# A change to a kernel

A Trainium2 kernel in raw Bass. Each change is traced through the code before it is run; then its result is given, and at the end why.

## The inputs

From the reference program:

~~~python
D_MODEL = 1024
BATCH = 1
SEQ = 512
DEPTH = 2
DEC_BATCH = 8
DEC_SEQ = 4
PAST_LEN = 1024
PAGE_SIZE = 128
W_CONV = D_MODEL // 4
W_POOL = D_MODEL // 4
W_ATTN = D_MODEL - W_CONV - W_POOL
N_HEADS = 8
HEAD_DIM = W_ATTN // N_HEADS
CONV_WIDTH = 3
POOL_WINDOWS = (2, 4, 8, 16)
POOL_GROUP = W_POOL // len(POOL_WINDOWS)
POOL_PREV = max(POOL_WINDOWS) - 1
IDX_HEADS = 8
IDX_DIM = 64
TOPK_MAX = 256
NUM_BUCKETS = 32
MAX_DISTANCE = 128
D_FF = ((8 * D_MODEL // 3 + 127) // 128) * 128
Q_BLOCK = 128
EPS = 1e-6
SPLITS = (W_CONV, W_CONV, W_CONV, W_POOL, W_ATTN, W_ATTN, W_ATTN, IDX_HEADS * IDX_DIM, IDX_DIM, IDX_HEADS)
D_IN = sum(SPLITS)
kernel_name = "hymba_conv_pool_dsa_macaron_step"
_drawn_inputs = setup_inputs
def setup_inputs(seed: int = 0) -> dict:
    key = jax.random.key(seed)
    ks = jax.random.split(key, 32)
    n_pages = PAST_LEN // PAGE_SIZE
    n_used = DEC_BATCH * n_pages
    n_phys = n_used + max(1, n_used // 4)
    f32 = jnp.float32
    def nrm(k, shape, scale=1.0):
        return jax.random.normal(k, shape, f32) * scale
    def gain(k, shape):
        return 1.0 + 0.01 * jax.random.normal(k, shape, f32)
    page_table = jax.random.permutation(ks[7], n_phys)[:n_used].reshape(DEC_BATCH, n_pages).astype(jnp.int32)
    return {
        'x_prompt': nrm(ks[0], (BATCH, SEQ, D_MODEL)),
        'x_sample': nrm(ks[1], (DEC_BATCH, DEC_SEQ, D_MODEL)),
        'cache_k': nrm(ks[2], (DEPTH, n_phys, PAGE_SIZE, N_HEADS, HEAD_DIM)),
        'cache_v': nrm(ks[3], (DEPTH, n_phys, PAGE_SIZE, N_HEADS, HEAD_DIM)),
        'cache_kidx': nrm(ks[4], (DEPTH, n_phys, PAGE_SIZE, IDX_DIM)),
        'state_conv': nrm(ks[5], (DEPTH, DEC_BATCH, CONV_WIDTH - 1, W_CONV)),
        'state_pool': nrm(ks[6], (DEPTH, DEC_BATCH, POOL_PREV, W_POOL)),
        'page_table': page_table,
        'norm_ffn1': gain(ks[8], (DEPTH, D_MODEL)),
        'ffn1_gate': nrm(ks[9], (DEPTH, D_MODEL, D_FF), D_MODEL ** -0.5),
        'ffn1_up': nrm(ks[10], (DEPTH, D_MODEL, D_FF), D_MODEL ** -0.5),
        'ffn1_down': nrm(ks[11], (DEPTH, D_FF, D_MODEL), D_FF ** -0.5),
        'norm_mix': gain(ks[12], (DEPTH, D_MODEL)),
        'w_in': nrm(ks[13], (DEPTH, D_MODEL, D_IN), D_MODEL ** -0.5),
        'conv_w': nrm(ks[14], (DEPTH, CONV_WIDTH, W_CONV), 0.5),
        'pool_w': nrm(ks[15], (DEPTH, len(POOL_WINDOWS), POOL_GROUP, POOL_GROUP), POOL_GROUP ** -0.5),
        'pool_scale': gain(ks[16], (DEPTH, W_POOL)),
        'w_o': nrm(ks[17], (DEPTH, D_MODEL, D_MODEL), D_MODEL ** -0.5),
        'norm_ffn2': gain(ks[18], (DEPTH, D_MODEL)),
        'ffn2_gate': nrm(ks[19], (DEPTH, D_MODEL, D_FF), D_MODEL ** -0.5),
        'ffn2_up': nrm(ks[20], (DEPTH, D_MODEL, D_FF), D_MODEL ** -0.5),
        'ffn2_down': nrm(ks[21], (DEPTH, D_FF, D_MODEL), D_FF ** -0.5),
        'rel_bias': nrm(ks[22], (NUM_BUCKETS, N_HEADS), 0.5),
        'norm_final': gain(ks[23], (D_MODEL,)),
    }
def setup_inputs(seed=0):
    import zlib
    import numpy as np
    out = dict(_drawn_inputs(seed))
    spreads = {}
    factors = {'norm_ffn1': 4.194,
     'norm_mix': 2.67,
     'pool_scale': 8.0,
     'norm_ffn2': 8.0,
     'norm_final': 5.796}
    for name, (base, spread) in spreads.items():
        noise = np.random.default_rng([zlib.crc32(name.encode()), seed]).standard_normal(out[name].shape)
        drawn = base * np.exp(spread * noise) if base else spread * noise
        out[name] = __import__('jax').numpy.asarray(drawn.astype(out[name].dtype))
    for name, factor in factors.items():
        out[name] = (out[name] * factor).astype(out[name].dtype)
    return out
~~~

## The kernel

This version passes the check below. Parts that the changes do not touch are left out, as marked.

~~~python
from contextlib import ExitStack
import numpy as np
import concourse.bass as bass
from concourse import mybir
F32 = mybir.dt.float32
F32R = mybir.dt.float32r
I32 = mybir.dt.int32
ACT = mybir.ActivationFunctionType
ALU = mybir.AluOpType
ds = bass.ds
P = 128
D, SEQ, DEPTH, DB, DT, PAST, PAGE = 1024, 512, 2, 8, 4, 1024, 128
DFF, NH, HD, IH, ID = 2816, 8, 64, 8, 64
WC, WP, WA = 256, 256, 512
# ... lines 15 to 25 left out
QB = SEQ // P
# ... lines 27 to 140 left out
S_IN = 2 + 5 * DEPTH
WT_OPS = 19
def trunk(nc, a):
    ctx = ExitStack()
    with ctx:
        sem_n = [0]
        def sem(name):
            sem_n[0] += 1
            return ctx.enter_context(nc.semaphore(name))
# ... lines 150 to 197 left out
        kn_stage = at("kn_stage", [P, 4, WA], r_whi)
        kn_last = at("kn_last", [DB * DT, WA], r_whi + 8192)
# ... lines 200 to 218 left out
        vn = at("vn", [P, 5, WA], r_vn)
# ... lines 220 to 227 left out
        vecs = at("vecs", [P, DEPTH * 32 + 8], region((DEPTH * 32 + 8) * 4))
# ... lines 229 to 234 left out
        cut = at("cut", [64, 4], region(32))
# ... lines 236 to 239 left out
        relx = at("relx", [32, DT, P], r_cz + 2048)
        epsb = at("epsb", [P, 1], region(32))
        pt_sb = at("pt_sb", [1, DB * NPG], region(DB * NPG * 4), I32)
        vrows = at("vrows", [P, P], r_cz + 4096)
        srow = at("srow", [P, 2, WC], r_vn + 4096)
        r_stage = r_cat + 4 * TOK * 4 + 4096
        tail_st = at("tail_st", [47, 2, P], r_stage + 1280)
        conv_st = at("conv_st", [6 * DB, 2, 2 * P], r_stage + 2304)
        ki_st = at("ki_st", [P, 5, ID], r_stage)
        cat_hi = lambda c: h_lo[:, c, :] if c < 4 else h_hi[:, c, :]
        cat_lo = lambda c: h_lo[:, c + 4, :] if c < 4 else h_hi[:, c - 4, :]
        C = lambda name, rows=P, n=None, off=0: cst[0:rows, CO[name] + off:CO[name] + off + (n or _CW[name])]
        ident = C('ident')
        halves = lambda ap: ap.rearrange("p (a b) -> p a b", a=2)
        WOFF = {1: 0, 2: 2 * P, 3: 5 * P}
        ps = ctx.enter_context(nc.psum_tensor("ps", [P, 8, 512], F32))
        pair = lambda p, rows=P, n=HT: ps[0:rows, 2 * p:2 * p + 2, 0:n]
        gain = lambda l, ph, c: vecs[:, l * 32 + 8 * ph + c:l * 32 + 8 * ph + c + 1]
        lvec = lambda l, off: vecs[:, l * 32 + off:l * 32 + off + 1]
        loaded = [sem(f"raw_loaded{r}") for r in range(RAW_SLOTS)]
        units_hi = sem("units_hi")
        units_split = sem("units_split")
        tiles = sem("tiles")
        x_updates = sem("x_updates")
        sq_done, ssum_done = sem("sq_done"), sem("ssum_done")
        sum_mm, root_done, rms_done = sem("square_sum_mm"), sem("rms_root_done"), sem("rms_done")
        final_mm, final_root, final_rms = sem("final_sum_mm"), sem("final_root_done"), sem("final_rms_done")
        gr_done, up_done = sem("gate_scaled_done"), sem("up_scaled_done")
        normed_done, hhi_done, h_ready = sem("normed_done"), sem("hhi_done"), sem("h_ready")
        gained = sem("gained")
        h_odd = sem("h_odd_ready")
        silu_done, gu_done = sem("silu_done"), sem("gu_done")
        acthi_done, act_ready = sem("acthi_done"), sem("act_ready")
        s_ident, s_cst = sem("identity_loaded"), sem("constants_loaded")
        s_in, s_rel, s_oh, s_scr = sem("start_loads"), sem("rel_bias_loaded"), sem("onehots_loaded"), sem("bias_scratch")
        s_xrow = [sem(f"xrow{t}") for t in range(5)]
        zeroed, relx_done, tp_done = sem("zeroed"), sem("relx_done"), sem("tp_done")
        vecs_done, st_loaded, pw_loaded, st_done = sem("vecs_done"), sem("st_loaded"), sem("pw_loaded"), sem("st_done")
        z_done, wt_done, relu_done, iacc_done = sem("z_done"), sem("wt_done"), sem("relu_done"), sem("iacc_done")
        kidx_loaded = sem("kidx_loaded")
        kit_done, score_mm, srelu_done, sc_done = sem("kit_done"), sem("score_mm"), sem("srelu_done"), sem("sc_done")
        topk, masks_done, swapped = sem("topk_steps"), sem("masks_done"), sem("best_swapped")
        pool_chain = sem("pool_chain")
        ucx_done, d_done, qz_done = sem("ucx_done"), sem("d_done"), sem("qz_done")
        tail_done, pm_done, kin_done = sem("tail_done"), sem("pm_done"), sem("kin_done")
        kn_done, vn_done = sem("k_natural_done"), sem("v_natural_done")
        k_loaded = [sem(f"k_loaded{n}") for n in range(4)]
        v_loaded = [sem(f"v_loaded{n}") for n in range(6)]
        ring_act, ring_dve = sem("ring_emptied_act"), sem("ring_emptied_dve")
        logit_mm = sem("logit_mm")
        slog_done, sexp_done, snorm_done = sem("slog_done"), sem("sexp_done"), sem("snorm_done")
        sout_mm = sem("sout_mm")
        own_done = sem("own_done")
        strip_loaded = sem("strip_loaded")
# ... lines 294 to 300 stand in the diff
        def hold(eng, who, s, v):
            eng.wait_ge(s, v)
            eng.sem_inc(passed[who], 1)
        def unit0(l, ph):
            return l * U_LAYER + (0, U_FFN, U_FFN + U_MIX)[ph]
        def tile0(l, ph):
            return l * T_LAYER + T_START + (0, T_FFN, T_FFN + T_MIX)[ph]
        def x0(l, ph):
            return l * X_LAYER + X_START + (0, 8 * FB, 8 * FB + 8, X_LAYER)[ph]
        def T(l, name):
            return tile0(l, 1) + MIX_NO[name] + 1
        def norm_no(l, ph):
            return l * 3 + ph
        def raw_loads(l, ph, i, c):
            twice = 16 if c % 3 < 2 else 0
            before = (0, U_FFN, U_FFN + U_MIX)[ph] // 3
            return l * (16 * (U_LAYER // 3) + twice) + 32 * i + 16 * (before + c // 3 + 1) + (twice if ph else 0)
        TAIL = SEQ - 15
        NEWROWS = DB * DT
        rows_of = lambda t: P if t < 4 else NEWROWS
        CONV_TAPS, POOL_SC = 24, 30
        block = ctx.enter_context(nc.Block())
        @block.sync
        def _(sp):
            def load(l, ph, i, c, dst, src):
                hold(sp, "sp", units_split, unit0(l, ph) + 6 * i + c + 1)
                sp.dma_start(dst, src).then_inc(loaded[c % 3], 16)
            def k_rows(c):
                return raw[:, c % 3, :].rearrange("p (k n) -> p k n", k=KC)
            def index_pages(l, b, pgs):
                for pg in pgs:
                    page = sp.value_load(pt_sb[0:1, ds(b * NPG + pg, 1)], min_val=0, max_val=last_page)
                    sp.dma_start(kipages[:, pg, ds(b, 1), :].rearrange("p o d -> p (o d)"), a['cache_kidx'][l, page, :, :]).then_inc(kidx_loaded, 16)
            def ffn(l, f):
                ph = 2 * f
                gate, up = (a[f'ffn{f + 1}_{n}'].rearrange("l (k p) f -> l p k f", p=P) for n in ('gate', 'up'))
                down = a[f'ffn{f + 1}_down']
                def gate_up(i, j, c0):
                    for n, w in enumerate((gate, gate, up, up)):
                        load(l, ph, j, c0 + n, k_rows(c0 + n), w[l, :, :, ds(i * 256 + P * (n % 2), P)])
                def down_rows(i, j, c0):
                    for m in range(2):
                        load(l, ph, j, c0 + m, raw[:, (c0 + m) % 3, :], down[l, ds(i * 256 + m * P, P), :])
                gate_up(0, 0, 0)
                if f == 0:
                    with sp.Fori(0, DB) as j:
                        gate_up(j + 1, j, 4)
                        hold(sp, "sp", tiles, tile0(l, 0) + 1)
                        index_pages(l, j, range(0, NPG // 2))
                        if l == 0:
                            hold(sp, "sp", tp_done, 3)
                            sp.dma_start(a['scratch'][:, ds(16 * j, 16), :], tp_sb[:, :].unsqueeze(1).to_broadcast([NH, 16, NTP])).then_inc(s_scr, 16)
                        down_rows(j, j, 8)
                        index_pages(l, j, range(NPG // 2, NPG))
                with sp.Fori(0 if f else DB, FB - 1) as j:
                    gate_up(j + 1, j, 4)
                    down_rows(j, j, 8)
                down_rows(FB - 1, 0, U_FFN - 2)
            def x_rows(t):
                src = (a['x_prompt'][0, t * P:(t + 1) * P, :] if t < 4
                       else a['x_sample'].rearrange("b t d -> (b t) d"))
                sp.dma_start(yst[0:rows_of(t), t, :], src).then_inc(s_xrow[t], 16)
            sp.dma_start(cst[:, 0:P], a['consts'][:, 0:P]).then_inc(s_ident, 16)
            for t in range(5):
                x_rows(t)
            w_in = a['w_in'].rearrange("l (k p) f -> l p k f", p=P)
            w_o = a['w_o'].rearrange("l (k p) f -> l p k f", p=P)
            ck, cv = (a[n].rearrange("l n p h d -> l n p (h d)") for n in ('cache_k', 'cache_v'))
            last_page = a['cache_k'].shape[1] - 1
            first_col = dict(QI=C_QI, CG=C_CG, XIN=C_XIN, BG=C_BG, U=C_U, Q=C_Q, K=C_K, V=C_V)
            page_no = {}
            def pages(l, u, dst, src, s, keep=False):
                for q in range(4):
                    at_ = (4 * (u // NPG) + q) * NPG + u % NPG
                    page = page_no.pop(at_, None)
                    if page is None:
                        page = sp.value_load(pt_sb[0:1, at_:at_ + 1], min_val=0, max_val=last_page)
                    if keep:
                        page_no[at_] = page
                    sp.dma_start(dst[:, q, :], src[l, page, :, :]).then_inc(s, 16)
            for l in range(DEPTH):
                ffn(l, 0)
                if l == 0:
                    sp.dma_start(a['pool_sample'].rearrange("l b t c -> (l b) t c")[:, 0:11, :],
                                 a['state_pool'].rearrange("l b t c -> (l b) t c")[:, DT:15, :]).then_inc(out_small, 16)
                hold(sp, "sp", tiles, tile0(l, 0) + 1)
                sp.dma_start(srow[0:DB * 15, 0, :], a['state_pool'].rearrange("l b t c -> l (b t) c")[l, :, :]).then_inc(st_loaded, 16)
                sp.dma_start(srow[0:DB * 2, 1, :], a['state_conv'].rearrange("l b t c -> l (b t) c")[l, :, :]).then_inc(st_loaded, 16)
                for g in range(4):
                    r = 64 * (g % 2)
                    sp.dma_start(pw[r:r + 64, g // 2, r:r + 64], a['pool_w'][l, g, :, :]).then_inc(pw_loaded, 16)
                for c in range(4):
                    k0, s = 4 * (c % 2), raw[:, c % 3, 0:512].rearrange("p (k n) -> p k n", k=4)
                    if c < 2:
                        load(l, 1, 0, c, s[:, :, 0:ID], w_in[l, :, k0:k0 + 4, C_KI:C_KI + ID])
                        sp.dma_start(s[:, :, ID:2 * ID], w_in[l, :, k0:k0 + 4, C_KI:C_KI + ID]).then_inc(loaded[c % 3], 16)
                    else:
                        load(l, 1, 0, c, s, w_in[l, :, k0:k0 + 4, D_IN - P:D_IN])
                def z_unit(n):
                    f0 = first_col[Z_TILES[n][:-1]] + P * int(Z_TILES[n][-1])
                    load(l, 1, 0, n + 2, k_rows(n + 2), w_in[l, :, :, f0:f0 + P])
                for n in range(2, 6):
                    z_unit(n)
                for n in range(6, 26):
                    z_unit(n)
                    if n == 24:
                        hold(sp, "sp", topk, l * TOPK_STEPS + 157)
                        for e in range(2):
                            sp.dma_start(best[32 * e:32 * e + 32, 1, :], best[32 - 32 * e:64 - 32 * e, 0, :]).then_inc(swapped, 16)
                def keys(u):
                    hold(sp, "sp", tiles, T(l, f'K{u - 4}_3' if u >= 4 else ('U1', 'V1', 'V3', 'V3')[u]))
                    pages(l, u, kp[KSLOT[u]], ck, k_loaded[KSLOT[u]], keep=u in KEPT)
                for u in range(4):
                    keys(u)
                hold(sp, "sp", s_scr, 16 * DB)
                src = bass.AP(a['scratch'].tensor, P - 1, [[NTP - 1, P], [P * NTP, NH], [1, 2 * P]])
                sp.dma_start(strip[:, :, :], src).then_inc(strip_loaded, 16)
                hold(sp, "sp", kin_done, l * 2 + 2)
                sp.dma_start(a['kidx_prompt'].rearrange("l b (t p) d -> l p (b t) d", p=P)[l, :, :, :], ki_st[:, 0:4, :]).then_inc(out_small, 16)
# ... lines 420 to 427 stand in the diff
                    elif VSLOT[v] >= 2:
                        hold(sp, "sp", tiles, T(l, f'K{LAST_KEYS_IN[VSLOT[v]]}_3'))
                    pages(l, v, vp[VSLOT[v]], cv, v_loaded[VSLOT[v]])
                for u in range(4, 16):
                    keys(u)
                    if u >= VFIRST:
                        vals(u - VFIRST)
                for v in range(5, 16):
                    vals(v)
                    if v == 11:
                        hold(sp, "sp", tiles, T(l, 'PN1'))
                        for n in range(3):
                            load(l, 1, 0, 28 + n, k_rows(28 + n), w_o[l, :, :, n * P:(n + 1) * P])
                for n in range(3, 8):
                    load(l, 1, 0, 28 + n, k_rows(28 + n), w_o[l, :, :, n * P:(n + 1) * P])
                ffn(l, 1)
            for t in range(5):
                sp.wait_ge(y_done[t], 1)
                dst = (a['y_prompt'][0, t * P:(t + 1) * P, :] if t < 4 else a['y_sample'].rearrange("b t d -> (b t) d"))
# ... lines 447 to 454 stand in the diff
        def _(act):
            def hi(l, ph, i, c, n=1024, slot_free=None):
                if slot_free is not None:
                    act.wait_ge(tiles, slot_free)
                act.wait_ge(loaded[c % 3], raw_loads(l, ph, i, c))
                act.activation(w_hi[:, c % 6, 0:n], raw[:, c % 3, 0:n], ACT.Copy).then_inc(units_hi, 1)
            def square(k, c):
                if c >= 3:
                    act.wait_ge(ssum_done, k * (KC - 1) + c - 2)
                slot = 1 + c % 2 if c else 0
                act.activation(sq[:, slot, :], xT[:, c, :], ACT.Square).then_inc(sq_done, 1)
            def split_x(l, ph, xready):
                k = norm_no(l, ph)
                for c in range(KC):
                    act.wait_ge(x_updates, xready - (KC - 1 - c))
                    act.activation(h_hi[:, c, :], xT[:, c, :], ACT.Copy, scale=gain(l, ph, c)).then_inc(hhi_done, 1)
                    if c % 2:
                        act.activation(normed[:, c // 2, :], xT[:, c, :], ACT.Copy, scale=gain(l, ph, c)).then_inc(gained, 1)
                    square(k, c)
            def squares(k, xready):
                for c in range(KC):
                    act.wait_ge(x_updates, xready - (KC - 1 - c))
                    square(k, c)
            def final_x(xready):
                for c in range(KC):
                    act.wait_ge(x_updates, xready - (KC - 1 - c))
                    act.activation(yT[:, c, :], xT[:, c, :], ACT.Copy, scale=gain(DEPTH, 0, c)).then_inc(hhi_done, 1)
                    square(3 * DEPTH, c)
            def root(k, p):
                act.wait_ge(sum_mm, k + 1)
                act.activation(halves(rms[:, :]), pair(p), ACT.Sqrt, scale=1.0 / D, bias=epsb[:, 0:1]).then_inc(root_done, 1)
            def split_h(l, ph):
                for c in range(KC):
                    act.wait_ge(normed_done, l * KC + c + 1)
                    act.activation(h_hi[:, c, :], normed[:, c % 4, :], ACT.Copy, scale=gain(l, ph, c)).then_inc(hhi_done, 1)
                    if c % 2:
                        act.activation(normed[:, c % 4, :], normed[:, c % 4, :], ACT.Copy, scale=gain(l, ph, c)).then_inc(gained, 1)
            def ffn(l, f):
                ph = 2 * f
                t0, s0 = tile0(l, ph), (l * 2 + f) * 2 * FB
                def silu_of(i, m):
                    act.wait_ge(gr_done, s0 + 2 * i + m + 1)
                    act.activation(silu[:, m, :], silu[:, m, :], ACT.Silu).then_inc(silu_done, 1)
                def act_high(i, buf):
                    for m in range(2):
                        act.wait_ge(gu_done, s0 + 2 * i + m + 1)
                        act.activation(act_hi[:, buf, m, :], gated[:, m, :], ACT.Copy).then_inc(acthi_done, 1)
                root(norm_no(l, ph), 3)
                hi(l, ph, 0, 3)
                silu_of(0, 0)
                silu_of(0, 1)
                hi(l, ph, 0, 4)
                hi(l, ph, 0, 5)
                act_high(0, 0)
                def step(j, buf):
                    for c in range(6, 12):
                        hi(l, ph, j, c, slot_free=t0 + 12 * j + (-5, -4, 4, 4, 5, 6)[c - 6])
                        if c < 8:
                            silu_of(j + 1, c - 6)
                    act_high(j + 1, buf)
                with act.Fori(0, (FB - 1) // 2) as jj:
                    step(2 * jj, 1)
                    step(2 * jj + 1, 0)
            act.dma_start(rel_sb[:, :], a['rel_bias']).then_inc(s_rel, 16)
            for l in range(DEPTH):
                for n, v in enumerate(('norm_ffn1', 'norm_mix', 'norm_ffn2')):
                    act.dma_start(vrows[l * 32 + 8 * n:l * 32 + 8 * n + 8, :],
                                  a[v][l, :].rearrange("(c p) -> c p", p=P)).then_inc(s_in, 16)
                act.dma_start(vrows[l * 32 + 24:l * 32 + 30, :],
                              a['conv_w'][l, :, :].rearrange("j (c p) -> (j c) p", p=P)).then_inc(s_in, 16)
                act.dma_start(vrows[l * 32 + 30:l * 32 + 32, :],
                              a['pool_scale'][l, :].rearrange("(c p) -> c p", p=P)).then_inc(s_in, 16)
            act.dma_start(vrows[DEPTH * 32:DEPTH * 32 + 8, :],
                          a['norm_final'].rearrange("(c p) -> c p", p=P)).then_inc(s_in, 16)
            act.dma_start(pt_sb[0:1, :], a['page_table'].rearrange("(o b) n -> o (b n)", o=1)).then_inc(s_in, 16)
            act.dma_start(oh[:, :], a['onehots']).then_inc(s_oh, 16)
            act.dma_start(cst[:, P:NCONST], a['consts'][:, P:NCONST]).then_inc(s_cst, 16)
            act.wait_ge(vecs_done, 1)
            act.wait_ge(x_updates, X_START)
            for c in range(KC):
                act.activation(h_hi[:, c, :], xT[:, c, :], ACT.Copy, scale=gain(0, 0, c)).then_inc(hhi_done, 1)
                if c in (1, 2):
                    hi(0, 0, 0, c - 1)
            hi(0, 0, 0, 2)
            act.wait_ge(tiles, 7)
            act.activation(far_sb[:, :], ps[0:NH, 4, 0:1], ACT.Copy, scale=-1.0).then_inc(tp_done, 1)
            act.wait_ge(tp_done, 2)
            act.activation(tp_sb[:, P - 1:NTP], ps[0:NH, 4, 0:NTN], ACT.Identity, bias=far_sb[:, 0:1]).then_inc(tp_done, 1)
            for c in range(KC):
                square(0, c)
            for l in range(DEPTH):
                ffn(l, 0)
                for c in range(3):
                    hi(l, 1, 0, c, 512, slot_free=tile0(l, 0) + 12 * (FB - 2) + (7, 8, 16)[c])
                squares(norm_no(l, 1), x0(l, 1))
                root(norm_no(l, 1), 2)
                def index_keys(r):
                    act.wait_ge(tiles, T(l, f'KIT{r}'))
                    if r == 3:
                        act.wait_ge(s_scr, 16 * DB)
                    act.activation(kidxT[r][:, 0:PAST].rearrange("p (a b) -> p a b", a=2), pair(r % 2, P, 512), ACT.Copy).then_inc(kit_done, 1)
                act.wait_ge(tiles, T(l, 'ST'))
                act.activation(states[:, :, :], ps[:, 6:8, 0:136], ACT.Copy).then_inc(st_done, 1)
                index_keys(0)
                index_keys(1)
                hi(l, 1, 0, 3, 512)
                split_h(l, 1)
                index_keys(2)
                index_keys(3)
                zdst = {'KI': ki[:, :], 'WI': wi[:, :]}
                zscale = {f'Q{c}': SCALE for c in range(4)}
                for c in range(4):
                    zdst |= {f'QI{c}': qi[:, c, :], f'Q{c}': qT[:, c, :], f'K{c}': kT[:, c, :], f'V{c}': v_sb[:, c, :]}
                for j in range(2):
                    zdst |= {n + str(j): cz[:, q, :] for q, n in enumerate(('CG', 'XIN', 'BG', 'U'))}
                def z(name):
                    act.wait_ge(tiles, T(l, name))
                    act.activation(halves(zdst[name]), pair(Z_PAIR[Z_NO[name]]), ACT.Copy, scale=zscale.get(name, 1.0)).then_inc(z_done, 1)
                def hi_m(c):
                    prev = c - 6
                    name = ('KI' if prev < 2 else Z_TILES[max(prev - 2, 1)] if prev < 28 else f'WO{prev - 28}')
                    hi(l, 1, 0, c, slot_free=T(l, name))
                def hi_o(c):
                    if c < 30:
                        act.wait_ge(sout_mm, l * 16 + 8)
                        hi(l, 1, 0, c)
                    elif c < 34:
                        act.wait_ge(sout_mm, l * 16 + (15, 16)[(c - 30) // 2])
                        hi(l, 1, 0, c)
                    else:
                        hi(l, 1, 0, c, slot_free=T(l, f'WO{c - 34}'))
                def z_with_hi(first, last, ahead=4):
                    for n in range(first, last):
                        if n + ahead < 6:
                            hi(l, 1, 0, n + ahead)
                        else:
                            hi_m(n + ahead)
                        z(Z_TILES[n])
                def prompt_relu(n):
                    L = (2 + n % 3) * P
                    act.wait_ge(tiles, T(l, f'IS{n}'))
                    if n >= 2:
                        act.wait_ge(iacc_done, l * 27 + 2 * (n - 1))
                    act.activation(prelu[:, n % 2, :, 0:L], pair(2 + n % 2, P, L), ACT.Relu, scale=ID ** -0.5).then_inc(relu_done, 1)
                def sample_relu(g):
                    act.wait_ge(score_mm, l * 2 + g + 1)
                    act.activation(srelu[:, g, :, :], ps[:, 0:3, 0:LT], ACT.Relu, scale=ID ** -0.5).then_inc(srelu_done, 1)
                z_with_hi(0, 4)
                for n in range(3):
                    prompt_relu(n)
                z_with_hi(4, 5)
                for n in range(3, 6):
                    prompt_relu(n)
                z_with_hi(5, 6)
                for n in range(6, 10):
                    prompt_relu(n)
                sample_relu(0)
# ... lines 612 to 616 left out
                for dst in (work_s, keep_s):
                    act.activation(dst[:, :].rearrange("p (a b) -> p a b", a=2), ps[0:64, 0:2, 0:LH // 2], ACT.Copy).then_inc(sc_done, 1)
# ... lines 619 to 641 left out
                for t in range(5):
                    act.wait_ge(tiles, T(l, f'NT{t}'))
                    act.activation(vn[0:rows_of(t), t, :], ps[0:rows_of(t), NT_BANK[t] + 1, :], ACT.Copy).then_inc(vn_done, 1)
                def from_ring(name, dst, n=512):
                    act.wait_ge(tiles, T(l, name))
                    act.activation(dst, ps[:, RING_BANKS[RING_NO[name] % NRB], 0:n], ACT.Copy).then_inc(ring_act, 1)
# ... lines 648 to 653 left out
                for s in range(STEPS):
                    t = TICK_AT.get(s, -1)
                    if s < KSTEPS:
                        for q in (0, 2, 3):
                            if q == 0 and s >= 2:
                                hold(act, "act", logit_mm, l * 16 + s - 1)
# ... lines 660 to 683 left out
                    if s in CAT_AT:
                        c = CAT_AT[s]
                        if c == 0:
                            hold(act, "act", logit_mm, (l + 1) * 16)
# ... lines 688 to 706 left out
                if l + 1 < DEPTH:
# ... lines 708 to 710 left out
            final_x(x0(DEPTH, 0))
# ... lines 712 to 715 left out
            for t in (0, 2, 4):
                act.wait_ge(tiles, T_START + DEPTH * T_LAYER + 1 + t)
                b0 = 2 * (t % 3)
                act.activation(yst[0:rows_of(t), t, :].rearrange("p (a b) -> p a b", a=2), ps[0:rows_of(t), b0:b0 + 2, :], ACT.Copy,
                               scale=rtok[0:rows_of(t), t:t + 1]).then_inc(y_done[t], 1)
        @block.gpsimd
        def _(pool):
# ... lines 723 to 744 left out
            for l in range(DEPTH):
# ... lines 746 to 789 left out
                    link(pool.memset(e[:, 0:15], 0.0))
                    link(pool.tensor_copy(ext_new[:, :, 0:15], new(states[:, j, 0:120], 15)))
                    link(pool.tensor_copy(e[:, 15:15 + SEQ], u[:, 0:SEQ]))
                    link(pool.tensor_copy(ext_new[:, :, 15:19], new(u[:, SEQ:TOK], DT)))
                    link(pool.tensor_tensor(s[:, 1:NPX], e[:, 1:NPX], e[:, 0:NPX - 1], ALU.add))
                def pool_diff(j):
                    u, (d, m, w) = cz[:, 3, :], pb
                    link(pool.tensor_scalar(m[:, 15:NPX], w[:, 15:NPX], cst[:, CO['rwin'] + j:CO['rwin'] + j + 1], None, ALU.mult))
                    link(pool.tensor_tensor(m[:, 15:31], w[:, 15:31], cst[:, CO['rcnt'] + 16 * j:CO['rcnt'] + 16 * j + 16], ALU.mult))
                    link(pool.tensor_tensor(d[:, 0:SEQ], m[:, 15:15 + SEQ], u[:, 0:SEQ], ALU.subtract))
                    pool.tensor_tensor(new(d[:, SEQ:TOK], DT), new(m[:, 15 + SEQ:NPX], 19)[:, :, 15:19], new(u[:, SEQ:TOK], DT), ALU.subtract).then_inc(d_done, 1)
                    hold(pool, "pool", d_done, l * 2 + j + 1)
                for c in range(14):
                    if c == 4:
                        low_odd(l, 1)
                    lo(l, 1, 0, c, 512 if c < 4 else 1024)
                conv_products(0)
                lo(l, 1, 0, 14)
                conv_sum(0, 0)
                lo(l, 1, 0, 15)
                conv_sum(0, 1)
                lo(l, 1, 0, 16)
                windows(0, 0)
                lo(l, 1, 0, 17)
                hold(pool, "pool", units_split, unit0(l, 1) + 18 + RAW_SLOTS)
                windows(0, 1)
                lo(l, 1, 0, 18)
                pool_diff(0)
                lo(l, 1, 0, 19)
                for c in range(20, 28):
                    lo(l, 1, 0, c)
                hold(pool, "pool", units_split, unit0(l, 1) + 28 + RAW_SLOTS)
                conv_products(1)
                hold(pool, "pool", z_done, l * 26 + 14)
                hold(pool, "pool", tiles, T(l, 'KIN'))
                link(pool.memset(qz[:, :, :, :], 0.0))
                for h in range(NH):
                    r = 64 * (h % 2)
                    ins = pool.tensor_copy(qz[r:r + 64, h // 2, :, DT * h:DT * (h + 1)], new(qT[r:r + 64, h // 2, SEQ:TOK], DT))
                    ins.then_inc(qz_done, 1)
                hold(pool, "pool", qz_done, (l + 1) * NH)
                hold(pool, "pool", tiles, T(l, 'PM0'))
                for part in range(2):
                    conv_sum(1, part)
                for part in range(2):
                    windows(1, part)
                pool_diff(1)
                hold(pool, "pool", tail_done, l * 6 + 6)
                pool.dma_start(a['pool_prompt'].rearrange("l b t (j c) -> l (b t) j c", c=P)[l, :, :, :], tail_st[0:15, :, :]).then_inc(out_tail, 16)
                for t in range(DT):
                    pool.dma_start(a['pool_sample'].rearrange("l b t (j c) -> l b t j c", c=P)[l, :, 11 + t, :, :],
                                 tail_st[15 + t:15 + t + 4 * DB - 3:4, :, :]).then_inc(out_tail, 16)
                for t in range(2):
# ... lines 843 to 857 stand in the diff
                ffn(l, 2)
        @block.vector
        def _(dve):
            def add_square(k, c):
                dve.wait_ge(sq_done, k * KC + c + 1)
                if c > 1:
                    dve.wait_ge(ssum_done, k * (KC - 1) + c - 1)
                dve.tensor_tensor(sq[:, 0, :], sq[:, 0, :], sq[:, 1 + c % 2, :], ALU.add).then_inc(ssum_done, 1)
            def recip(k):
                dve.wait_ge(root_done, k + 1)
                dve.reciprocal(rms[:, :], rms[:, :]).then_inc(rms_done, 1)
            def norm(l):
                k = norm_no(l, 1)
                recip(k)
                dve.wait_ge(rms_done, k + 1)
                for c in range(KC):
                    if c >= 4:
                        dve.wait_ge(h_odd if c % 2 else h_ready, k * (KC // 2) + c // 2 - 1)
                    dve.tensor_tensor(normed[:, c % 4, :], xT[:, c, :], rms[:, :], ALU.mult).then_inc(normed_done, 1)
                    if c % 2:
                        dve.wait_ge(hhi_done, k * KC + c)
                        dve.scalar_tensor_tensor(h_lo[:, c - 1, :], normed[:, (c - 1) % 4, :], gain(l, 1, c - 1), h_hi[:, c - 1, :].bitcast(F32),
                                                 ALU.mult, ALU.subtract).then_inc(h_ready, 1)
            def low_x(l, ph, c):
                dve.wait_ge(hhi_done, norm_no(l, ph) * KC + c + 1)
                dve.scalar_tensor_tensor(h_lo[:, c, :], xT[:, c, :], gain(l, ph, c), h_hi[:, c, :].bitcast(F32),
                                         ALU.mult, ALU.subtract).then_inc(h_ready, 1)
            def ffn(l, f):
                ph = 2 * f
                t0, s0, xb = tile0(l, ph), (l * 2 + f) * 2 * FB, x0(l, ph)
                nxt = (l, 1) if f == 0 else (l + 1, 0)
                recip(norm_no(l, ph))
                dve.wait_ge(rms_done, norm_no(l, ph) + 1)
                def gate_up(i, tile, again=True):
                    def up(m):
                        if again:
                            dve.wait_ge(act_ready, s0 + 2 * i + m - 1)
                        dve.wait_ge(tiles, tile + 2 + m)
                        dve.tensor_tensor(halves(gated[:, m, :]), pair(2 + m), halves(rms[:, :]), ALU.mult).then_inc(up_done, 1)
                        dve.wait_ge(silu_done, s0 + 2 * i + m + 1)
                        dve.wait_ge(up_done, s0 + 2 * i + m + 1)
                        dve.tensor_tensor(gated[:, m, :], gated[:, m, :], silu[:, m, :], ALU.mult).then_inc(gu_done, 1)
                    for m in range(2):
                        if again:
                            dve.wait_ge(gu_done, s0 + 2 * i + m - 1)
                        dve.wait_ge(tiles, tile + m)
                        dve.tensor_tensor(halves(silu[:, m, :]), pair(m), halves(rms[:, :]), ALU.mult).then_inc(gr_done, 1)
                    up(0)
                    up(1)
                def act_low(i, buf):
                    for m in range(2):
                        dve.wait_ge(acthi_done, s0 + 2 * i + m + 1)
                        dve.tensor_tensor(act_lo[:, buf, m, :], gated[:, m, :], act_hi[:, buf, m, :].bitcast(F32), ALU.subtract).then_inc(act_ready, 1)
# ... lines 911 to 924 left out
                for c in range(KC):
                    add_chunk(FB - 1, t0 + T_FFN - 7, c)
                    if nxt[1] == 0 and nxt[0] < DEPTH and c % 2:
# ... lines 928 to 939 left out
            for t in range(5):
                dve.wait_ge(tiles, t + 1 + t // 4)
                r = rows_of(t)
                if t == 4:
                    dve.tensor_copy(vecs[:, :], ps[:, 2, 0:DEPTH * 32 + 8]).then_inc(vecs_done, 1)
# ... lines 945 to 958 left out
            for l in range(DEPTH):
# ... lines 960 to 1002 left out
                for dst in (work_s, keep_s):
                    dve.memset(dst[0:32, PAST // 2:LH], TAKEN).then_inc(masks_done, 1)
                    new = dst[32:64, PAST // 2:LH]
# ... lines 1006 to 1015 left out
                rows = [work_p[:, WOFF[qb]:WOFF[qb] + (qb + 1) * P] for qb in range(1, QB)]
                for r in range(TOPK_P // 8):
                    at0 = l * TOPK_STEPS + 10 * r
                    first, second = best[:, 0, 16 * r:16 * r + 8], best[:, 0, 16 * r + 8:16 * r + 16]
                    largest(top8[:, 0, :], rows[0], at0 - 4)
                    largest(first, work_s[:, :], at0 - 1)
                    largest(top8[:, 1, :], rows[1], at0 - 2)
                    strike(work_s[:, :], first, at0 + 2)
                    largest(top8[:, 2, :], rows[2], at0)
                    strike(rows[0], top8[:, 0, :], at0 + 1)
                    largest(second, work_s[:, :], at0 + 4)
                    strike(rows[1], top8[:, 1, :], at0 + 3)
                    strike(work_s[:, :], second, at0 + 7)
                    strike(rows[2], top8[:, 2, :], at0 + 5)
# ... lines 1030 to 1057 left out
                for t in range(5):
                    dve.wait_ge(tiles, T(l, f'NT{t}'))
                    dve.tensor_copy(kn_stage[:, t, :] if t < 4 else kn_last[:, :], ps[0:rows_of(t), NT_BANK[t], :]).then_inc(kn_done, 1)
                def from_ring(name, dst, n=512, rows=P):
                    dve.wait_ge(tiles, T(l, name))
                    dve.tensor_copy(dst, ps[0:rows, RING_BANKS[RING_NO[name] % NRB], 0:n]).then_inc(ring_dve, 1)
                def s_half(g, hf):
                    hold(dve, "dve", logit_mm, l * 16 + 8 * g + 4 * hf + 4)
# ... lines 1066 to 1125 left out
                for s in range(STEPS):
# ... lines 1127 to 1131 left out
                    if s < KSTEPS:
                        if s >= 2:
                            dve.wait_ge(logit_mm, l * 16 + s - 1)
# ... lines 1135 to 1174 left out
            for t in (1, 3):
                dve.wait_ge(tiles, T_START + DEPTH * T_LAYER + 1 + t)
# ... lines 1177 to 1179 left out
        def _(pe):
# ... lines 1181 to 1254 left out
            for t in range(5):
                r = rows_of(t)
                if t == 4:
                    pe.wait_ge(s_in, 16 * S_IN)
                    pe.wait_ge(x_updates, 2)
                    nv = DEPTH * 32 + 8
# ... lines 1261 to 1274 left out
            for l in range(DEPTH):
# ... lines 1276 to 1398 left out
                for t in range(5):
                    r = rows_of(t)
# ... lines 1401 to 1415 left out
                for t in range(5):
                    r, bank = rows_of(t), NT_BANK[t]
                    if t == 3:
                        hold(pe, "pe", tail_done, l * 6 + 6)
                    if t == 4:
                        hold(pe, "pe", kn_done, l * 5 + 2)
                        hold(pe, "pe", vn_done, l * 5 + 2)
# ... lines 1423 to 1426 left out
                def ring_bank(name):
                    no = RING_NO[name]
                    if no < NRB:
                        hold(pe, "pe", (kn_done, kn_done, vn_done)[no], l * 5 + (3, 1, 1)[no])
# ... lines 1431 to 1442 left out
                def sample_logits(u):
                    g, pg = u // NPG, u % NPG
                    if u == 0:
                        hold(pe, "pe", qz_done, (l + 1) * NH)
                        hold(pe, "pe", masks_done, (l + 1) * MASK_OPS)
                        hold(pe, "pe", vn_done, l * 5 + 5)
# ... lines 1449 to 1460 left out
                    ins.then_inc(logit_mm, 1)
# ... lines 1462 to 1480 left out
                def values(v):
# ... lines 1482 to 1494 left out
                    if pg == NPG - 1:
                        for q in range(4):
                            mine = slice(32 * q, 32 * q + 32)
                            ins = pe.matmul(ps[mine, 2, :], pTn[g][:, mine], vn[0:NEWROWS, 4, :], start=False, stop=True)
# ... lines 1499 to 1522 left out
                def prompt_values(m):
# ... lines 1524 to 1527 left out
                    for e in range(2):
                        h = 2 * (m % 4) + e
                        for kb in range(QB_OF(m) + 1):
                            ins = pe.matmul(ps[64 * e:64 * e + 64, 7, 0:P], vn[:, kb, HD * h:HD * (h + 1)], pTp[:, e, P * kb:P * (kb + 1)],
                                            start=kb == 0, stop=kb == QB_OF(m))
                    ins.then_inc(tiles, 1)
                for s in range(STEPS):
# ... lines 1535 to 1541 left out
                    if s == 1:
                        hold(pe, "pe", kn_done, l * 5 + 4)
                        hold(pe, "pe", vn_done, l * 5 + 4)
# ... lines 1545 to 1579 left out
            def final_turn(t):
                r = rows_of(t)
                if t >= 3:
                    pe.wait_ge(y_done[t - 3], 1)
                else:
                    pe.wait_ge(x_updates, x0(DEPTH, 0) - 3 + t)
                for c in range(KC):
                    pe.wait_ge(hhi_done, 3 * DEPTH * KC + c + 1)
# ... lines 1588 to 1591 left out
            pe.wait_ge(ssum_done, (3 * DEPTH + 1) * (KC - 1))
            for t in range(5):
                ins = pe.matmul(ps[0:rows_of(t), 6, t:t + 1], sq[:, 0, P * t:P * t + rows_of(t)], ones[:, 0:1], start=True, stop=True)
# ... lines 1595 to 1600 left out
_OUTS = [('y_prompt', (1, SEQ, D)), ('y_sample', (DB, DT, D)),
         ('k_prompt', (DEPTH, 1, SEQ, NH, HD)), ('v_prompt', (DEPTH, 1, SEQ, NH, HD)), ('kidx_prompt', (DEPTH, 1, SEQ, ID)),
         ('conv_prompt', (DEPTH, 1, 2, WC)), ('pool_prompt', (DEPTH, 1, 15, WP)),
         ('k_sample', (DEPTH, DB, DT, NH, HD)), ('v_sample', (DEPTH, DB, DT, NH, HD)), ('kidx_sample', (DEPTH, DB, DT, ID)),
         ('conv_sample', (DEPTH, DB, 2, WC)), ('pool_sample', (DEPTH, DB, 15, WP))]
def kernel(**inputs):
# ... lines 1607 to 1616 left out
    for name, shape in _OUTS:
        aps[name] = nc.dram_tensor(f"out_{name}", shape, F32, kind="ExternalOutput").ap()
# ... lines 1619 to 1621 left out
    return tuple(r.results[0][f"out_{name}"] for name, _ in _OUTS)
~~~

## The check

Each version is built for the chip and then run in the instruction-level simulator with its race detector on. The run must end, and the outputs must be finite and agree with the reference within bounds. A version can fail by a data race, a semaphore race, a deadlock, NaN or inf, wrong values, a read of memory that it has not written, or a refusal by the build. The simulator fills memory that was never written with NaN and refuses most reads of bytes that still belong to an earlier tile. The race detector takes semaphore waits and drains, with what follows from them, as order. Queue order serves between TensorE's matmuls and transposes, except in the row-tile case below; on another engine it does not order a compute instruction's write after an earlier compute instruction's read, whatever the distance. It also counts as data races, when nothing orders them, two engines on one PSUM bank and 32-partition quadrant, reads included; two matmuls from different row tiles of one tiling mode into one bank and quadrant; and two Pool instructions in which different Q7 cores both read or both write the same 16 partitions, the cores being counted from each operand's start partition. A wait on an engine's compute instruction covers its earlier compute instructions. Most reads of SBUF or PSUM bytes last written under another tensor's name are refused, padding included.

## Change 1, to the kernel above

~~~diff
--- before.py
+++ after.py
@@ -294,7 +294,7 @@
         plog_done, pexp_done, pnorm_done = sem("plog_done"), sem("pexp_done"), sem("pnorm_done")
         po_done = sem("po_done")
         cathi_done, cat_ready = sem("cathi_done"), sem("cat_ready")
-        out_nat = [sem("out_nat0"), sem("out_nat1")]
+        out_k, out_v = ([sem(f"out_{n}{i}") for i in range(2)] for n in "kv")
         out_small, out_tail, y_done = sem("out_small"), sem("out_tail"), [sem(f"y_done{t}") for t in range(5)]
         s_y = [sem("out_y0"), sem("out_y1")]
         passed = {n: sem(f"passed_{n}") for n in ("sp", "act", "pool", "dve", "pe")}
@@ -420,8 +420,8 @@
                 sp.dma_start(a['kidx_sample'].rearrange("l b t d -> l (b t) d")[l, :, :], ki_st[0:NEWROWS, 4, :]).then_inc(out_small, 16)
                 def vals(v):
                     if v == 0:
-                        hold(sp, "sp", out_nat[0], (l + 1) * 96)
-                        hold(sp, "sp", out_nat[1], (l + 1) * 64)
+                        hold(sp, "sp", out_k[0], (l + 1) * 48)
+                        hold(sp, "sp", out_k[1], (l + 1) * 32)
                     prev = [w for w in range(v) if VSLOT[w] == VSLOT[v]]
                     if prev:
                         hold(sp, "sp", sout_mm, l * 16 + prev[-1] + 1)
@@ -447,8 +447,9 @@
                 sp.dma_start(dst, yst[0:rows_of(t), t, :]).then_inc(s_y[t % 2], 16)
             sp.wait_ge(s_y[0], 48)
             sp.wait_ge(s_y[1], 32)
-            sp.wait_ge(out_nat[0], DEPTH * 96)
-            sp.wait_ge(out_nat[1], DEPTH * 64)
+            for out in (out_k, out_v):
+                sp.wait_ge(out[0], DEPTH * 48)
+                sp.wait_ge(out[1], DEPTH * 32)
             sp.wait_ge(out_small, 16 + DEPTH * 16 * OUT_SMALL)
             sp.wait_ge(out_tail, DEPTH * 16 * OUT_TAIL)
         @block.scalar
@@ -843,15 +844,17 @@
                     pool.dma_start(a['conv_sample'].rearrange("l b t (j c) -> l b t j c", c=P)[l, :, t, :, :],
                                  conv_st[4 + t:4 + t + 6 * DB - 5:6, :, 0:P]).then_inc(out_tail, 16)
                 pool.dma_start(a['conv_prompt'].rearrange("l b t (j c) -> l (b t) j c", c=P)[l, :, :, :], conv_st[0:2, :, P:2 * P]).then_inc(out_tail, 16)
-                def natural_rows(t):
+                def natural_rows(name, t, rows, out):
+                    dst = (a[name + '_prompt'].rearrange("l b s h d -> l (b s) (h d)")[l, t * P:(t + 1) * P, :] if t < 4
+                           else a[name + '_sample'].rearrange("l b s h d -> l (b s) (h d)")[l, :, :])
+                    pool.dma_start(dst, rows).then_inc(out[t % 2], 16)
+                for t in range(5):
                     hold(pool, "pool", kn_done, l * 5 + t + 1)
-                    hold(pool, "pool", vn_done, l * 5 + t + 1)
-                    for n, rows in (('k', kn_stage[:, t, :] if t < 4 else kn_last[:, :]), ('v', vn[0:rows_of(t), t, :])):
-                        dst = (a[n + '_prompt'].rearrange("l b s h d -> l (b s) (h d)")[l, t * P:(t + 1) * P, :] if t < 4
-                               else a[n + '_sample'].rearrange("l b s h d -> l (b s) (h d)")[l, :, :])
-                        pool.dma_start(dst, rows).then_inc(out_nat[t % 2], 16)
+                    natural_rows('k', t, kn_stage[:, t, :] if t < 4 else kn_last[:, :], out_k)
+                hold(pool, "pool", vn_done, l * 5 + 5)
+                hold(pool, "pool", logit_mm, (l + 1) * 16)
                 for t in range(5):
-                    natural_rows(t)
+                    natural_rows('v', t, vn[0:rows_of(t), t, :], out_v)
                 for c in range(28, 36):
                     lo(l, 1, 0, c)
                 assert steps[0] == POOL_CHAIN, steps
~~~

### Trace

1. The hunks, in order.
   - Hunk 1 replaces the pair `out_nat` with two pairs, `out_k` and `out_v`. That is two more semaphores.
   - Hunk 2 makes SP at `vals(0)` wait on `out_k[0] >= (l+1)*48` and `out_k[1] >= (l+1)*32`. The old waits were 96 and 64 on `out_nat`.
   - Hunk 3 makes the end of the kernel wait on both pairs at `DEPTH*48` and `DEPTH*32`.
   - Hunk 4 makes Pool issue five K stores from `kn_stage`/`kn_last`, then hold on `vn_done` and on `logit_mm >= (l+1)*16`. It then issues five V stores from `vn` on `out_v`, followed by `lo(l,1,0,28..35)`.

2. Counts. `out[t % 2]` gets t = 0, 2, 4 on index 0, which is 3*16 = 48 per layer. Index 1 gets t = 1, 3, which is 32. Layer 0 needs 48/32 and layer 1 needs 96/64. The waits name full totals of what has been issued so far: `out_k` for layer 1 is issued only in layer 1, and 96 needs all six of its stores. No partial count can satisfy them. `out_v` is waited on only at the end, for 96/64, again the full total. The numbers are right.

3. Addresses and operands of the stores. `dst` for t < 4 is rows t*128 to t*128+127 of the prompt, against a [128, 512] source. For t = 4 it is the 32 sample rows, against `kn_last` [32, 512] or `vn[0:32, 4, :]`. `rows` is evaluated at each call with the current t. These are plain SBUF-to-DRAM copies in float32 and are legal from Pool. The shapes are unchanged.

4. Are the source bytes written before each read? K store t holds `kn_done >= 5l+t+1`, and DVE adds one per t after `tensor_copy(kn_stage[:, t, :] ...)`. V stores hold `vn_done >= 5l+5`, and ACT adds five per layer. In layer 1 the value 10 can come only from that layer's last copy. All source bytes are in place.

5. Can the new `logit_mm` hold form a cycle? Pool stops before `lo(28)` until 16 logit increments of the layer have come.
   - `load(c)` needs `units_split >= unit0+c+1`. Pool's own line `units_split, unit0(l,1)+28+RAW_SLOTS` shows that the count after 28 units is `unit0+31`.
   - Loads 28, 29 and 30 need `unit0+29`, `+30` and `+31`, all reached before Pool stops. Load 31 needs `+32`, which is `lo(28)`.
   - On SP, `keys(4..15)` and all of `vals(0..15)` stand before load 31. Loads 28-30 sit after `vals(11)` and do not need the blocked work. All key pages can therefore be issued.

6. Does ACT block on the Pool work before the logits finish? `hi_o(28)` and `hi_o(29)` wait for `sout_mm >= 16l+8` and for loads that step 5 shows are available. `hi_o(30)` and `hi_o(31)` wait for `sout_mm` at 16l+15, a value of group 1, whose softmax comes after that group's logits. Load 31, the first one dependent on the new hold, is therefore asked for only after the logits. `qz_done`, which `sample_logits(0)` needs from Pool, comes earlier in Pool's stream. Part of the PE and ACT step loops is left out, but the printed lines close no cycle.

7. Who reuses the K staging bytes? `kn_stage` starts at `r_whi` and spans 8192 bytes, with `kn_last` after it. Value pages start at `vals(0)`, which waits for all the K stores of the layer. SP issues those pages, and `hi_o(28)` to `hi_o(33)` wait on `sout_mm` values that depend on such pages. The K half keeps its completion wait before reuse.

8. Who reuses the V bytes? The removed `out_nat` waits covered K and V stores together: 96 is three K and three V stores on index 0. The new waits at `vals(0)` cover K only. After the diff `out_v` has exactly one waiter, SP at the very end. The name is new, so unchanged left-out lines cannot wait on it.

9. Which write comes next to `vn`? `vn = at("vn", [P, 5, WA], r_vn)` gives each t 512*4 = 2048 bytes per partition. Tile t = 2 is thus at 4096..6143 of the region. `srow = at("srow", [P, 2, WC], r_vn + 4096)` is 2*256*4 = 2048 bytes at the same 4096..6143. In layer 1 SP issues `sp.dma_start(srow[0:DB * 15, 0, :], ...)`, partitions 0..119, bytes 4096..5119. It also loads `srow[0:16, 1, :]` at bytes 5120..6143. The layer-0 V store of t = 2 reads all 128 partitions of both ranges, so the overlap is real.

10. Is that layer-0 store finished by then, through another chain? SP's guards before the `srow` load are `hold(... tiles, tile0(1,0)+1)` and, earlier, `units_split` for the FFN loads. `units_split` progress implies that Pool ran `lo(28)` and hence issued the V stores before it. Issuing is not completing: the Trainium skill's DMA page says that the ordering available to a kernel is the DMA's completion semaphore, and `out_v` is that semaphore. PE matmuls and Pool `lo` work do not wait on it. The many microseconds between the two make stale bytes unlikely in time but provide no edge.

11. Could another Pool DMA's wait cover it? The `out_tail` stores of layer 0 are issued before the V stores, so their completion says nothing about later ones. The `out_k` stores of layer 1 are issued long after the layer-1 `srow` load and are waited on only at `vals(0)`. The same DMA page also states that completion is not FIFO per issuing engine. No cover is found.

12. A second place has the same gap. In layer 1 ACT writes `vn[0:rows_of(t), t, :]` after `tiles >= T(1, 'NT{t}')`. The SP hold on layer 0's V completion, which formerly preceded all this, is gone. This would be a write after an unfinished DMA read for every t, met later than the `srow` load. Within layer 0 the new `logit_mm` hold only delays when the reads start and does not show when they end.

13. Weighing. Counts, operands and progress hold. The fault is the missing wait on `out_v` before `r_vn` is reused in layer 1. It is unordered on every schedule, so a race detector would report it whatever the simulated timing. Any numeric effect would need a very late DMA and ranks below. The forecast is a data race between the layer-0 V store's read of `vn` and a later write of those bytes, most plainly the layer-1 `srow` load.

Verdict before the run: it fails with a data race (chance of passing: 6 in 100).

### Result

The version failed with a data race.

~~~text
RaceCondition: Single-core race (core 0)
WRITE(srow_138) without proper synchronization with prior op READ(vn_110) that updates out_v0 to 32, but this WRITE only waited on out_v0 >= 0. Both are SDMA packets (numbered per (queue, engine) ring, over the whole run, in the order their producers registered them): prior is packets on SWDGE queue 0 (qPoolDynamic) engines 0,1,2,3,4,5,6,7,8,9,10,11,12,13,14,15 (#15 on engine 0); current is packets on HWDGE queue of SP (qSPDynamicHW) engines 0,1,2,3,4,5,6,7,8,9,10,11,12,13,14 (#518 on engine 0): different DMA queues, and nothing but a waited semaphore orders packets across queues. Remedy: wait [cut]
Prior Instruction I-6077 :  PL DMACopy out=[dt.float32@out_v_prompt_set+131072:[[512, 128], [1, 512]]] in=[dt.float32@vn_110_set+1024:[[2560, 128], [1, 512]]] queue=qPoolDynamic mode=Copy oob_is_err=True cce_op=AluOpType.bypass single_packet=False ant_dge_precooked=False  update:S[out_v0]+=16
Current Instruction I-2281 :  SP DMACopy out=[dt.float32@srow_138_set:[[512, 120], [1, 256]]] in=[dt.float32@in_state_pool_set+30720:[[256, 120], [1, 256]]] queue=qSPDynamicHW mode=Copy oob_is_err=True cce_op=AluOpType.bypass single_packet=False ant_dge_precooked=True  update:S[st_loaded]+=16
~~~

## Trying a fix

Steps 8 to 10 found this: `out_v0` reaching 32 marks layer 0's t = 2 store, source `vn+1024`, and `srow_138` is layer 1's load. SP needs both `out_v` totals before that load; this also serves step 12's `vn` writes, whereas `vals(0)` would deadlock.

~~~diff
--- before.py
+++ after.py
@@ -385,4 +385,7 @@
                                  a['state_pool'].rearrange("l b t c -> (l b) t c")[:, DT:15, :]).then_inc(out_small, 16)
                 hold(sp, "sp", tiles, tile0(l, 0) + 1)
+                if l > 0:
+                    hold(sp, "sp", out_v[0], l * 48)
+                    hold(sp, "sp", out_v[1], l * 32)
                 sp.dma_start(srow[0:DB * 15, 0, :], a['state_pool'].rearrange("l b t c -> l (b t) c")[l, :, :]).then_inc(st_loaded, 16)
                 sp.dma_start(srow[0:DB * 2, 1, :], a['state_conv'].rearrange("l b t c -> l (b t) c")[l, :, :]).then_inc(st_loaded, 16)
~~~

The full counts 48 and 32 cover all five layer-0 V stores before either `srow` load. SP's later loads carry that order to ACT's `vn` writes and to Pool's next `out_v` increments, so no semaphore race should arise. Pool issued the stores before `lo(28)`, which SP's earlier loads already needed, so no cycle closes. The remaining risk is a left-out tile sharing `r_vn` that is written before this point, or another fault hidden so far. Chance of passing: 88 in 100.

The patched version passed the check.

The pass confirms that layer 0's V stores now finish before layer 1's `srow` loads and `vn` copies; it was not run on a chip. This cures the fault and keeps the split and the `logit_mm` hold. "SP needs both `out_v` totals before that load" is too wide: `srow` overlaps only tile 2, so `out_v[0]` serves it, and `out_v[1]` serves other writes such as the `vn` copies. Neither hold was tested alone. SP can no longer issue the layer-1 `srow` loads, or anything behind them, before layer 0's V stores have finished.

## Why change 1 failed

Bytes that a DMA store still reads may be overwritten by an engine, or by a DMA in another ring, only once a semaphore wait or a drain, with what follows from them, orders the write after the store's reads; a wait on that store's completion semaphore at its full count does. Within one ring a later packet's write does come after an earlier packet's read, but here the store runs on Pool's queue and the `srow` load on SP's. The message states the rule for packets on different queues, and the Trainium skill's DMA page agrees. Before the change, the `out_nat` holds in `vals(0)` covered K and V stores alike.

A chip has no such order either, so a late store could send out overwritten bytes. Two FFNs stand between the store and the load, so that is likely rare; not run.

The trace in hindsight. The forecast was right. Step 9 decided it, with `vn` tile 2 and `srow` on the same bytes. Step 8 had found the lost wait, and step 11 looked for other cover. Step 11 says that layer 1's `out_k` stores are waited on only at `vals(0)`; hunk 3 also waits on them at the end, which is later still and changes nothing. Step 6 leaned on left-out PE and ACT loops for progress. The patched version keeps the Pool `logit_mm` hold and passes, which settles that doubt for the simulator. The second place, in step 12, was not reported separately. The patched version adds no hold on ACT: SP's hold on both `out_v` semaphores comes before the layer-1 mixer loads that ACT waits for, and the passing run shows that this order reaches the `vn` copies.

To carry over. When one completion semaphore for several DMA stores is split, list every later write over each store's source bytes, aliases and the next layer's loads included. Unless the write is made by later packets in the same rings as the store's reads, find what orders it after them, such as a wait on the new semaphore that names the full total, made by the writer itself or passed on to it through later waits.
